# A change to a kernel

A Trainium2 kernel in raw Bass. Each change is traced through the code before it is run; then its result is given, and at the end why.

## The inputs

From the reference program:

~~~python
D_MODEL = 1024
BATCH = 1
SEQ = 1024
DEPTH = 1
ATTN_HEADS = 8
ATTN_HEAD_DIM = 64
ATTN_V_DIM = 2 * ATTN_HEAD_DIM
ATTN_WIDTH = ATTN_HEADS * 2 * ATTN_HEAD_DIM
Q_BLOCK = 128
CONV_WIDTH = 512
CONV_K = 3
POOL_WINDOWS = (2, 4, 8, 16)
POOL_GROUP = 128
POOL_WIDTH = POOL_GROUP * len(POOL_WINDOWS)
N_BRANCH = 3
D_FF = -(-8 * D_MODEL // (3 * 256)) * 256
EPS = 1e-6
OFF_Q = 0
OFF_K = OFF_Q + ATTN_WIDTH
OFF_V = OFF_K + ATTN_WIDTH
OFF_CB = OFF_V + ATTN_WIDTH
OFF_CC = OFF_CB + CONV_WIDTH
OFF_CH = OFF_CC + CONV_WIDTH
OFF_POOL = OFF_CH + CONV_WIDTH
OFF_GATE = OFF_POOL + POOL_WIDTH
IN_COLS = OFF_GATE + N_BRANCH * D_MODEL
kernel_name = "hybrid_diffattn_conv_pool_gated"
_drawn_inputs = setup_inputs
def setup_inputs(seed: int = 0) -> dict:
    key = jax.random.key(seed)
    ks = jax.random.split(key, 24)
    f32 = jnp.float32
    nrm = lambda k, shape, fan_in: jax.random.normal(k, shape, f32) * fan_in ** -0.5
    gain = lambda k, shape: 1.0 + 0.02 * jax.random.normal(k, shape, f32)
    L, D = DEPTH, D_MODEL
    return {
        "x": jax.random.normal(ks[0], (BATCH, SEQ, D), f32),
        "g_pre_mix": gain(ks[1], (L, D)),
        "w_in": nrm(ks[2], (L, D, IN_COLS), D),
        "b_gate": 0.02 * jax.random.normal(ks[3], (L, N_BRANCH * D), f32),
        "lambda_q1": 0.1 * jax.random.normal(ks[4], (L, ATTN_HEAD_DIM), f32),
        "lambda_k1": 0.1 * jax.random.normal(ks[5], (L, ATTN_HEAD_DIM), f32),
        "lambda_q2": 0.1 * jax.random.normal(ks[6], (L, ATTN_HEAD_DIM), f32),
        "lambda_k2": 0.1 * jax.random.normal(ks[7], (L, ATTN_HEAD_DIM), f32),
        "subln_g": gain(ks[8], (L, ATTN_V_DIM)),
        "w_attn_proj": nrm(ks[9], (L, ATTN_WIDTH, D), ATTN_WIDTH),
        "conv_w": nrm(ks[10], (L, CONV_K, CONV_WIDTH), CONV_K),
        "w_conv_proj": nrm(ks[11], (L, CONV_WIDTH, D), CONV_WIDTH),
        "pool_w": nrm(ks[12], (L, len(POOL_WINDOWS), POOL_GROUP, POOL_GROUP), POOL_GROUP),
        "pool_scale": 1.0 + 0.1 * jax.random.normal(ks[13], (L, POOL_WIDTH), f32),
        "w_pool_proj": nrm(ks[14], (L, POOL_WIDTH, D), POOL_WIDTH),
        "w_out": nrm(ks[15], (L, D, D), D),
        "g_post_mix": gain(ks[16], (L, D)),
        "g_pre_ffn": gain(ks[17], (L, D)),
        "w_gate_up": nrm(ks[18], (L, D, 2 * D_FF), D),
        "w_down": nrm(ks[19], (L, D_FF, D), D_FF),
        "g_post_ffn": gain(ks[20], (L, D)),
    }
def setup_inputs(seed=0):
    import zlib
    import numpy as np
    out = dict(_drawn_inputs(seed))
    spreads = {}
    factors = {'b_gate': 8.0,
     'lambda_k1': 4.161,
     'lambda_q2': 4.429,
     'subln_g': 6.254,
     'g_post_mix': 3.472,
     'g_pre_ffn': 3.462,
     'g_post_ffn': 18.538,
     'pool_scale': 2.692}
    for name, (base, spread) in spreads.items():
        noise = np.random.default_rng([zlib.crc32(name.encode()), seed]).standard_normal(out[name].shape)
        drawn = base * np.exp(spread * noise) if base else spread * noise
        out[name] = __import__('jax').numpy.asarray(drawn.astype(out[name].dtype))
    for name, factor in factors.items():
        out[name] = (out[name] * factor).astype(out[name].dtype)
    return out
~~~

## The kernel

This version passes the check below. Parts that the changes do not touch are left out, as marked.

~~~python
import math
from contextlib import ExitStack, contextmanager
import concourse.bass as bass
from concourse import mybir
F32 = mybir.dt.float32
F32R = mybir.dt.float32r
ALU = mybir.AluOpType
ACT = mybir.ActivationFunctionType
AX_X = mybir.AxisListType.X
P = 128
HALF = 512
EPS = 1e-6
MASKED = -1e30
WINDOWS = (2, 4, 8, 16)
HH, LL = 0, 1
PASSES = ((HH, HH), (HH, LL), (LL, HH))
class Count:
    def __init__(self):
        self.first, self.step, self.turn = 0, 0, 0
    def at(self, plus=0):
        v = self.first + plus
        return self.turn * self.step + v if self.step else v
    def slot(self, ring, plus=0):
        assert self.step % ring == 0
        return (self.first + plus) % ring
    def rounds(self, ring, plus=0):
        v = (self.first + plus) // ring
        return self.turn * (self.step // ring) + v if self.step else v
    def next(self, by=1):
        self.first += by
@contextmanager
def turns(eng, n, advance):
    before = {c: c.first for c in advance}
    with eng.Fori(0, n) as turn:
        for c, step in advance.items():
            c.step, c.turn = step, turn
        yield turn
        for c, step in advance.items():
            assert c.first - before[c] == step, (c.first - before[c], step)
            c.first, c.step, c.turn = before[c] + n * step, 0, 0
def wait_for(eng, sem, value):
    if not isinstance(value, int) or value > 0:
        eng.wait_ge(sem, value)
def wait_apart(eng, passed, sem, value):
    wait_for(eng, sem, value)
    if not isinstance(value, int):
        eng.sem_inc(passed, 1)
def build(nc, x, g_pre_mix, w_in, b_gate, lambda_q1, lambda_k1, lambda_q2, lambda_k2, subln_g,
          w_attn_proj, conv_w, w_conv_proj, pool_w, pool_scale, w_pool_proj, w_out, g_post_mix,
          g_pre_ffn, w_gate_up, w_down, g_post_ffn, out):
    _, S, D = x.shape
    HD = lambda_q1.shape[1]
    HV = 2 * HD
    HEADS = w_attn_proj.shape[1] // HV
    CW = conv_w.shape[2]
    CT = CW // P
    KT = D // P
    TT = S // P
# ... lines 59 to 62 left out
    assert S == D == 2 * HALF and KT == TT == HEADS == 8 and HV == P and CT == len(WINDOWS) == 4 and FC == 11
    OFF_Q, OFF_K, OFF_V = 0, D, 2 * D
    OFF_CB = 3 * D
# ... lines 66 to 74 left out
    with ctx:
        def sem(name):
            return ctx.enter_context(nc.semaphore(name))
# ... lines 78 to 81 left out
        RF = R2 + 65536
        RRAW = RF + 32768
# ... lines 84 to 88 left out
        def at(name, shape, dt, offset):
            return nc.alloc_sbuf_tensor_at(name, shape, dt, offset=offset)
# ... lines 91 to 96 left out
        w_o = at("w_o", [P, 2, KT, D], F32R, R2)
# ... lines 98 to 100 left out
        w_d = at("w_d", [P, 2, 2, 2, D], F32R, R2)
        ff_sum = at("ff_sum", [P, TT, D], F32, R2 + 32768)
        w_v = at("w_v", [P, 2, KT, D], F32R, R2)
        qt = at("qt", [P, 2, 2, S], F32R, R2)
        kt = at("kt", [P, 2, 2, S], F32R, R2 + 16384)
        vh = at("vh", [P, 2, 2, TT, HV], F32R, R2 + 32768)
        pt = at("pt", [P, 2, 2, TT, P], F32R, R2 + 49152)
        ya = at("ya", [P, 2, HEADS, S], F32R, R2)
# ... lines 109 to 120 left out
        x_pair = [at(f"x_pair{b}", [P, KT, 2 * P], F32, RF + 16384 + 8192 * b) for b in range(2)]
        x_b1 = at("x_b1", [P, HALF], F32, RF)
        x_a1 = at("x_a1", [P, HALF], F32, RF + 2048)
        x_a2 = at("x_a2", [P, HALF], F32, RF + 4096)
        conv_in = at("conv_in", [P, 2, 2 + S], F32, RF + 6144)
        stage = at("stage", [P, 2, S], F32, RM)
        x_raw = {name: at(f"x_raw_{name}", [P, 4, P], F32, RM + 8192 + 2048 * j)
                 for j, name in enumerate(("T1", "T2", "T3", "T4"))}
# ... lines 129 to 139 stand in the diff
        u_row = at("u_row", [P, 2, HV], F32, RF + 28672 + 2048)
        merged = at("merged", [P, KT, S], F32, RF)
        T_SLOTS = ("T3", "B11", "B21", "T2", "T4", "B22", "T1")
        t_op = {name: at(f"t_op_{name}", [P, 2, 4, P], F32R, RF + 4096 * j if j < 6 else RT)
                for j, name in enumerate(T_SLOTS)}
        pair = [at(f"pair{b}", [P, KT, 2 * P], F32, (RF + 24576, RRAW)[b]) for b in range(2)]
        raw_down = at("raw_down", [P, 2, 1024], F32, RF + 24576)
# ... lines 147 to 158 left out
        g_post_mix_b = at("g_post_mix_b", [P, D], F32, RM)
        g_pre_ffn_b = at("g_pre_ffn_b", [P, D], F32, RM + 4096)
        x1 = at("x1", [P, 2, D], F32, RM + 8192)
        row = at("row", [P, D], F32, RT)
        silu = at("silu", [P, S], F32, RM)
        hf_raw = at("hf_raw", [P, S], F32, RM + 4096)
        g_post_ffn_b = at("g_post_ffn_b", [P, D], F32, RM)
# ... lines 166 to 169 left out
        out_t = at("out_t", [P, TT, D], F32, RF)
# ... lines 171 to 177 left out
        g_sub = const("g_sub", [P, HV])
# ... lines 179 to 192 left out
        ps = ctx.enter_context(nc.psum_tensor("ps", [P, 8, 512], F32))
        TB = (4, 5)
# ... lines 195 to 201 stand in the diff
        conv_dram = nc.dram_tensor("conv_scratch", (CW, S), F32).ap()
        u_dram = nc.dram_tensor("u_scratch", (4 * P, S), F32).ap()
        hf_dram = nc.dram_tensor("hf_scratch", (FF, S), F32).ap()
# ... lines 205 to 208 left out
        evacuated = [sem(f"evacuated{i}") for i in range(4)]
# ... lines 210 to 218 left out
        squared, rstd_ready, rows_ready = sem("squared"), sem("rstd_ready"), sem("rows_ready")
        sp_passed, act_passed, pool_passed = sem("sp_passed"), sem("act_passed"), sem("pool_passed")
# ... lines 221 to 227 stand in the diff
        u_lo_ready, u_ready = sem("u_lo_ready"), sem("u_ready")
        pv_done, o_squared, o_scaled, y_ready = sem("pv_done"), sem("o_squared"), sem("o_scaled"), sem("y_ready")
        y_stored = [sem(f"y_stored{i}") for i in range(2)]
# ... lines 231 to 276 left out
        for j in (0, 2):
            XQ += [("U", OFF_POOL + j * P, j * P), ("G", OFF_GATE + D + j * P, D + j * P)]
        XQ += [("G", OFF_GATE + D + j * P, D + j * P) for j in (4, 6, 8, 10)]
# ... lines 280 to 288 left out
        def part_of(buf, c, half, pad=0):
# ... lines 290 to 304 left out
        def wait_evacuated(eng, g, plus=0):
            eng.wait_ge(evacuated[g.slot(4, plus)], g.rounds(4, plus + 4))
        block = ctx.enter_context(nc.Block())
        @block.sync
        def _(sp):
            n = Count()
            def load(src, cols=P):
                slot = n.slot(2)
                wait_apart(sp, sp_passed, w_lo, n.at(-1))
# ... lines 314 to 316 left out
                sp.dma_start(dst, src).then_inc(raw_landed[slot], 16)
                n.next()
            def tile_of(w, first, cols=P):
                return w[0].rearrange("(k p) c -> p k c", p=P)[:, :, bass.ds(first, cols)]
            def v_tile(m):
                k, c = v_part(m)
                return w_in[0, 0:D, OFF_V + c.start:OFF_V + c.stop].rearrange("(k p) c -> p k c", p=P)[:, k, :]
            for m in range(KT):
                sp.dma_start(first_tile(m).rearrange("p (k c) -> p k c", c=HALF), v_tile(m))\
                    .then_inc(first_landed[m], 16)
                if m == 3:
                    sp.dma_start(x_tile[:, 1, :], x[0, P:2 * P, :]).then_inc(x_first[1], 16)
# ... lines 329 to 332 left out
            with turns(sp, (HEADS - 2) // 2, {n: 4}) as it:
                for j in range(2):
                    load(tile_of(w_in, it * (2 * P) + (OFF_K + P * (2 + j))))
                    load(tile_of(w_in, it * (2 * P) + (OFF_Q + P * (2 + j))))
            for j in range(6):
# ... lines 338 to 344 stand in the diff
                    sp.wait_ge(xt_lo, 7 * (q - 1))
                sp.dma_start(x_pair[q % 2][:, :, :], tile_of(w_in, col, 2 * P)).then_inc(x_pair_landed[q % 2], 16)
            sp.wait_ge(x_products, made(NQ - 1, "P1"))
            for j in range(4, 8):
                load(tile_of(w_in, OFF_GATE + 2 * D + P * j))
            for m in range(KT):
# ... lines 351 to 353 left out
                if m == 5:
                    for b in range(4):
                        sp.wait_ge(conv_stored[b], 16 * 2)
# ... lines 357 to 368 left out
            quad = Count()
            def load_pair(b, first, col):
                if not first:
                    wait_apart(sp, sp_passed, t_lo, quad.at(-1) * 7)
                sp.dma_start(pair[b][:, :, :], tile_of(w_gate_up, col, 2 * P)).then_inc(pair_landed[b], 16)
                quad.next()
            sp.wait_ge(m_lo, TT)
# ... lines 376 to 378 left out
            sp.wait_ge(w_lo, n.at())
            load_pair(1, True, 2 * P + FF)
            with turns(sp, FC - 2, {quad: 2}) as it:
                load_pair(0, False, it * (2 * P) + 4 * P)
                load_pair(1, False, it * (2 * P) + (4 * P + FF))
            def load_down(src):
                slot = n.slot(2)
                wait_apart(sp, sp_passed, w_lo, n.at(-1))
                sp.dma_start(raw_down[:, slot, :], src).then_inc(raw_landed[slot], 16)
                n.next()
            stored = Count()
            def down_chunk(c):
                for f in range(2):
                    load_down(w_down[0, bass.ds(c * (2 * P) + P * f, P), :])
                for b in range(4):
                    wait_apart(sp, sp_passed, hf_stored[b], stored.at(1) * 16)
                stored.next()
                for f in range(2):
                    load_down(hf_dram[bass.ds(c * (2 * P) + P * f, P), :])
            sp.wait_ge(t_lo, 7 * (QUADS - 1))
            for f in range(2):
                load_down(w_down[0, P * f:P * (f + 1), :])
            sp.wait_ge(first_stored, 32)
            for f in range(2):
                load_down(hf_dram[P * f:P * (f + 1), :])
            with turns(sp, FC - 1, {n: 4, stored: 1}) as it:
                down_chunk(it + 1)
            for i in range(TT):
                sp.wait_ge(out_ready, i + 1)
                sp.dma_start(out[0, P * i:P * (i + 1), :], out_t[:, i, :]).then_inc(out_stored, 16)
            sp.wait_ge(out_stored, 16 * TT)
        @block.gpsimd
        def _(pool):
            x_h = x[0]
            step, g = Count(), Count()
            def did(ins):
                ins.then_inc(pool_step, 1)
                step.next()
                pool.wait_ge(pool_step, step.at())
            def rstd_of(b, kind):
                pool.wait_ge(half_ready, 1)
                did(pool.tensor_scalar(rstd[:, b, kind:kind + 1], ssq[:, b, kind:kind + 1], 1.0 / D, EPS,
# ... lines 421 to 428 left out
                pool.dma_start(lam_in[:, n, :], lam[0, :].partition_broadcast(P)).then_inc(lam_landed, 16)
            pool.dma_start(g_sub[:, :], subln_g[0, :].partition_broadcast(P)).then_inc(lam_landed, 16)
# ... lines 431 to 438 stand in the diff
                wait_for(pool, rows_ready, i - 1)
                rstd_of(i % 2, 0)
# ... lines 441 to 449 left out
            for c in range(2):
                did(pool.memset(mask[:, c, :], 0.0))
                pool.affine_select(out=mask[:, c, :], in_=mask[:, c, :], compare_op=ALU.is_ge, fill=MASKED,
                                   base=0, pattern=[[-1, P]], channel_multiplier=1).then_inc(mask_ready, 1)
# ... lines 454 to 466 stand in the diff
                pool.dma_start(conv_k[:, k, :], conv_w[0, k].rearrange("(c p) -> p c", p=P),
                               allow_slow_non_contiguous=True).then_inc(small_landed, 16)
            pool.dma_start(scale_p[:, :], pool_scale[0].rearrange("(c p) -> p c", p=P),
                           allow_slow_non_contiguous=True).then_inc(small_landed, 16)
            t, heads_in, heads_out = Count(), Count(), Count()
            pool.sem_inc(y_free, 2)
            def norm(i):
                b = i % 2
                pool.wait_ge(o_squared, t.at(1))
                wait_apart(pool, pool_passed, y_ready, t.at(-1))
                did(pool.tensor_scalar(o_scale[:, b:b + 1], o_ssq[:, b:b + 1], 1.0 / HV, EPS, ALU.mult, ALU.add))
# ... lines 478 to 481 left out
            def store_y(par, h):
                pool.wait_ge(tr_free[1], heads_out.at(1) * (TT + TT // 2) + TT)
                pool.dma_start(y_dram[bass.ds(h, 1)].rearrange("a p c -> (a p) c"),
# ... lines 485 to 497 stand in the diff
                        pool.wait_ge(y_stored[1 - par], heads_out.rounds(2, 1) * 16)
                        pool.sem_inc(y_free, 1)
            head(0, 0, first=True)
            with turns(pool, (HEADS - 2) // 2, {t: 16, step: 32, heads_in: 2, heads_out: 2}) as it:
                head(1, it * 2 + 1)
                head(0, it * 2 + 2)
            head(1, HEADS - 1, last=True)
            norm(6)
            norm(7)
            store_y(1, HEADS - 1)
            def xn_whole(dst, kh, half):
                s = slice(HALF * half, HALF * (half + 1))
                pool.tensor_tensor(dst, xn[:, HH, 4 * kh:4 * kh + 4, s].bitcast(F32),
                                   xn[:, LL, 4 * kh:4 * kh + 4, s].bitcast(F32), ALU.add).then_inc(xs_added, 1)
            pool.wait_ge(gates_first, 2)
            pool.wait_ge(pv_done, HEADS * TT)
# ... lines 514 to 518 left out
            for m in (2, 3):
                for half in range(2):
                    gi = 2 * TT + 2 * (m - 2) + half
                    pool.wait_ge(evacuated[gi % 4], gi // 4 + 1)
# ... lines 523 to 525 left out
            pool.tensor_tensor(s_raw[4][:, LL], s_raw[4][:, HH], s_raw[2][:, LL], ALU.subtract).then_inc(xs_added, 1)
            for m in (4, 5):
                for half in range(2):
                    gi = 2 * TT + 2 * (m - 2) + half
                    pool.wait_ge(evacuated[gi % 4], gi // 4 + 1)
# ... lines 531 to 557 left out
            def gate_used(n):
                gi = G_ATTN + 2 * n + 1 + 2 * min(max(n - 2, 0), 4) if n < KT else G_CONV + 2 * (n - KT) + 1
                pool.wait_ge(evacuated[gi % 4], gi // 4 + 1)
            pool.wait_ge(x_products, 7 * NQ)
            for h in range(HEADS):
# ... lines 563 to 566 left out
            for j in range(4):
                for half in range(2):
                    gi = G_TAIL + 2 * j + half
                    pool.wait_ge(evacuated[gi % 4], gi // 4 + 1)
                pool.dma_start(gate_dram[2 * D + P * (4 + j):2 * D + P * (5 + j), :], stage[:, j % 2, :])\
# ... lines 572 to 598 left out
            tile = Count()
            def residual(b, i, last=False):
                wait_apart(pool, pool_passed, squared, tile.at(TT + 1))
                rstd_of(b, 1)
                pool.wait_ge(x1_ready, tile.at(1))
                pool.dma_start(x1_dram[bass.ds(i * P, P), :], x1[:, b, :]).then_inc(x1_stored[b], 16)
                wait_apart(pool, pool_passed, x1_squared, tile.at(1))
                rstd_of(b, 2)
                if not last:
                    pool.wait_ge(x1_stored[b], tile.rounds(2, 2) * 16)
                    pool.wait_ge(hn_rows, tile.at(1))
                    pool.dma_start(x1[:, b, :], x_h[bass.ds((i + 2) * P, P), :]).then_inc(x_landed[b], 16)
                tile.next()
            with turns(pool, (TT - 2) // 2, {tile: 2, step: 4}) as it:
# ... lines 613 to 617 left out
            pool.wait_ge(tr_free[0], TT + HEADS * TT + 4)
            pool.wait_ge(tr_free[1], TT + HEADS * (TT + TT // 2) + 4)
            def whole(dst, kh, half):
                s = slice(HALF * half, HALF * (half + 1))
                pool.tensor_tensor(dst, hn[:, HH, 4 * kh:4 * kh + 4, s].bitcast(F32),
                                   hn[:, LL, 4 * kh:4 * kh + 4, s].bitcast(F32), ALU.add).then_inc(s_added, 1)
            whole(s_raw[2][:, HH], 0, 0)
            whole(s_raw[4][:, HH], 1, 0)
            pool.wait_ge(tr_free[1], TT + HEADS * (TT + TT // 2) + TT)
# ... lines 627 to 629 left out
            pool.tensor_tensor(s_raw[4][:, LL], s_raw[4][:, HH], s_raw[2][:, LL], ALU.subtract).then_inc(s_added, 1)
# ... lines 631 to 635 left out
            hidden = Count()
            with turns(pool, FC - 1, {hidden: 4}) as it:
                for c, half in ((0, 0), (0, 1), (1, 1), (1, 0)):
                    wait_apart(pool, pool_passed, hidden_ready, hidden.at(1))
                    pool.dma_start(hf_dram[bass.ds(it * (2 * P) + (2 * P + P * c), P), HALF * half:HALF * (half + 1)],
# ... lines 641 to 652 left out
        def _(act):
            n, r, g, p = Count(), Count(), Count(), Count()
            tr = [Count(), Count()]
            junk = ps[:, 6:8, :].rearrange("p a b -> p (a b)")
            def copy(dst, src, **kw):
                return act.activation(dst, src, ACT.Copy, **kw)
            def split(dst, elems=1024, cols=0, free=None):
                slot = n.slot(2)
                act.wait_ge(raw_landed[slot], n.rounds(2, 2 - KT) * 16)
# ... lines 662 to 664 left out
                copy(dst, src.rearrange("p (k c) -> p k c", c=cols) if cols else src).then_inc(w_hi, 1)
# ... lines 666 to 671 left out
            def transposed_hi(b, dst, blocks=4):
                wait_apart(act, act_passed, tr_done[b], tr[b].at(1))
                copy(dst, ps[:, TB[b], 0:P * blocks].rearrange("p (k t) -> p k t", t=P)).then_inc(tr_hi, 1)
                tr[b].next()
# ... lines 676 to 690 left out
            for m in range(KT):
                k, c = v_part(m)
                act.wait_ge(first_landed[m], 16)
                copy(w_v[:, HH, k, c], first_tile(m).rearrange("p (k c) -> p k c", c=HALF)).then_inc(w_hi, 1)
# ... lines 695 to 699 left out
            for i in range(TT):
# ... lines 701 to 706 left out
                if i == 3:
                    act.wait_ge(lam_dots, 2)
# ... lines 709 to 718 stand in the diff
                     scale=(1.0, HD ** -0.5)[which]).then_inc(proj_hi, 1)
                p.next()
            def raw_gates(which, half):
                act.wait_ge(proj_done, p.at(1))
                copy(gates_raw[:, which, HALF * half:HALF * (half + 1)], ps[:, PROJ_BANK, :]).then_inc(proj_lo, 1)
                p.next()
            def first_gates():
                act.wait_ge(diff_ready, HEADS * TT)
# ... lines 727 to 731 left out
            def sigmoid_half(dst, bias_col):
                wait_apart(act, act_passed, groups_done, g.at(1))
                act.activation(dst, ps[:, g.slot(4), :], ACT.Sigmoid, bias=bias_col)\
                    .then_inc(evacuated[g.slot(4)], 1)
# ... lines 736 to 739 left out
            def tokens(buf, m):
                return lambda half: buf[:, bass.ds(m, 1), HALF * half:HALF * (half + 1)]\
# ... lines 742 to 750 left out
            def take_u_lo(i):
                act.wait_ge(pv_done, t.at(-1))
                wait_for(act, u_ready, t.at(-2))
                copy(u_lo[:, :], ps[:, U_BANK, HV:2 * HV]).then_inc(u_lo_ready, 1)
# ... lines 755 to 761 left out
            def y_hi(par, i):
                if i == 0:
# ... lines 764 to 774 stand in the diff
                    before = (i - 1) % TT
                    for b in range(before // 4 + 1):
# ... lines 777 to 782 left out
                    split_ring((proj_done, p.at()))
                    first_gates()
# ... lines 785 to 792 stand in the diff
                        else:
                            proj_hi_of(1 - par, i // 4, i // 2 % 2)
# ... lines 795 to 798 left out
                if lag < 3 and not (first and i < 2):
                    square_o((i - 2) % TT)
# ... lines 801 to 813 stand in the diff
            for i in range(TT):
                step_of(1, i, last=True)
# ... lines 816 to 826 left out
            pr, sums_n = Count(), Count()
            def x_hi_of(name, q, summed=False):
# ... lines 829 to 834 left out
                copy(x_op[name][:, HH], src).then_inc(xt_hi, 1)
            def x_s_hi(kept):
                copy(s_op[kept][:, HH], s_raw[kept][:, LL]).then_inc(xs_hi, 1)
            def x_copy(dst, bank):
                copy(dst[:, :], ps[:, bank, :]).then_inc(x_copied, 1)
# ... lines 840 to 843 left out
            def direct_part(q):
# ... lines 845 to 856 left out
                else:
                    done = copy(part, src)
# ... lines 859 to 899 left out
            act.wait_ge(y_stored[0], 16 * HEADS // 2)
# ... lines 901 to 939 left out
            for m in range(KT):
# ... lines 941 to 943 left out
                if m < 4:
                    act.wait_ge(d_ready, 2 * m + 2)
                    copy(yp[:, HH, m, :], d_raw[:, :]).then_inc(d_hi, 1)
# ... lines 947 to 957 left out
            def merged_hi(i, newer=0):
                wait_apart(act, act_passed, groups_done, g.at(-newer))
                copy(ring[:, r.slot(2), HH, :].rearrange("p (k t) -> p k t", t=P),
                     merged[:, :, bass.ds(i * P, P)]).then_inc(m_hi, 1)
# ... lines 962 to 992 left out
            def silu_half(half):
                act.wait_ge(groups_done, g.at(1))
                act.activation(silu[:, HALF * half:HALF * (half + 1)], ps[:, g.slot(4), :], ACT.Silu)\
                    .then_inc(evacuated[g.slot(4)], 1)
# ... lines 997 to 999 left out
            def t_hi_of(name, b, summed=False):
# ... lines 1001 to 1006 left out
                copy(t_op[name][:, HH], src).then_inc(t_hi, 1)
            def bank_copy(dst, bank):
                copy(dst[:, :], ps[:, bank, :]).then_inc(copied, 1)
# ... lines 1010 to 1012 left out
            def ff_quad(kind, first=False, last=False):
# ... lines 1014 to 1028 left out
                if not last:
                    t_hi_of("T3", 1 - kind, True)
                    act.wait_ge(pair_landed[1 - kind], quad.rounds(2, 3) * 16)
# ... lines 1032 to 1057 left out
            def split_down(dst, free=None):
                slot = n.slot(2)
                act.wait_ge(raw_landed[slot], n.rounds(2, 2 - KT) * 16)
# ... lines 1061 to 1063 left out
                copy(dst, src if len(dst.shape) == 2 else src.rearrange("p (a c) -> p a c", a=2)).then_inc(w_hi, 1)
                n.next()
            def s_hi_of(kept):
                copy(s_op[kept][:, HH], s_raw[kept][:, LL]).then_inc(s_hi, 1)
# ... lines 1068 to 1096 left out
            with turns(act, FC - 3, {pr: 14, quad: 2, chunk: 1, sums_n: 8}):
# ... lines 1098 to 1108 left out
            with turns(act, (FC - 3) // 2, {n: 8, g: 4 * TT}):
# ... lines 1110 to 1122 left out
        def _(dve):
            n, r, g, p = Count(), Count(), Count(), Count()
            tr = [Count(), Count()]
            trs, step = Count(), Count()
            def did(ins):
                ins.then_inc(dve_step, 1)
                step.next()
                dve.wait_ge(dve_step, step.at())
            def lo(dst, src, hi):
                return dve.tensor_tensor(dst, src, hi.bitcast(F32), ALU.subtract)
            def split(buf, elems=1024, cols=0):
# ... lines 1134 to 1136 left out
                lo(buf(LL), src.rearrange("p (k c) -> p k c", c=cols) if cols else src, buf(HH)).then_inc(w_lo, 1)
# ... lines 1138 to 1142 left out
            def transposed_lo(b, buf, blocks=4):
                dve.wait_ge(tr_hi, trs.at(1))
                lo(buf(LL), ps[:, TB[b], 0:P * blocks].rearrange("p (k t) -> p k t", t=P), buf(HH))\
                    .then_inc(tr_free[b], 1)
                trs.next()
# ... lines 1148 to 1155 left out
            for m in range(KT):
                k, c = v_part(m)
                dve.wait_ge(w_hi, n.at(1))
                lo(w_v[:, LL, k, c], first_tile(m).rearrange("p (k c) -> p k c", c=HALF), w_v[:, HH, k, c])\
# ... lines 1160 to 1168 left out
            for i in range(TT):
# ... lines 1170 to 1182 left out
                if i == 4:
                    dve.wait_ge(lam_exps, 1)
# ... lines 1185 to 1191 stand in the diff
                buf, s = (kt, qt)[which], slice(HALF * half, HALF * (half + 1))
                dve.scalar_tensor_tensor(buf[:, par, LL, s], ps[:, proj_bank(first, half), :], (1.0, HD ** -0.5)[which],
# ... lines 1194 to 1204 stand in the diff
                did(dve.reciprocal(rsums[:, s, :], sums[:, s, :]))
                did(dve.tensor_scalar(d_scale[:, b:b + 1], sums[:, s, 0:1], rsums[:, s, 1:2], neg_lam[:, :],
# ... lines 1207 to 1222 left out
            def sum_u(i):
                dve.wait_ge(u_lo_ready, t.at(-1))
                dve.tensor_tensor(u_row[:, i % 2, :], ps[:, U_BANK, 0:HV], u_lo[:, :], ALU.add).then_inc(u_ready, 1)
            def y_lo(par, i):
                transposed_lo(1, lambda s: y_out[:, par, s, P * i:P * (i + 1)].rearrange("p (k t) -> p k t", t=P), 1)
            def step_of(par, i, lag=0, first=False, last=False):
# ... lines 1229 to 1241 left out
                if lag == 1:
                    split_next()
# ... lines 1244 to 1251 stand in the diff
                    sum_u((i - 2) % TT)
                if not (first and i < 4):
                    y_lo(par if i >= 4 else 1 - par, (i - 4) % TT)
# ... lines 1255 to 1268 stand in the diff
            for i in range(TT):
                step_of(1, i, last=True)
# ... lines 1271 to 1276 left out
            sums_n, t_n = Count(), Count()
# ... lines 1278 to 1287 left out
            def x_lo_of(name, q):
                dve.wait_ge(xt_hi, t_n.at(1))
                src = x_raw[name][:, :, :] if name in x_raw else corner(x_pair[q % 2], name)
                lo(x_op[name][:, LL], src, x_op[name][:, HH]).then_inc(xt_lo, 1)
                t_n.next()
            def x_s_lo(kept, n_hi):
                dve.wait_ge(xs_hi, n_hi)
                lo(s_op[kept][:, LL], s_raw[kept][:, LL], s_op[kept][:, HH]).then_inc(xs_lo, 1)
# ... lines 1296 to 1364 left out
            dve.wait_ge(pv_done, HEADS * TT)
            did(dve.tensor_tensor(s_raw[1][:, LL], xn[:, HH, 0:4, HALF:S].bitcast(F32),
                                  xn[:, LL, 0:4, HALF:S].bitcast(F32), ALU.add))
            split_next()
            dve.wait_ge(xs_added, 1)
            dve.tensor_tensor(s_raw[3][:, LL], s_raw[2][:, HH], s_raw[1][:, LL], ALU.subtract).then_inc(xs_summed, 1)
            dve.wait_ge(xs_summed, 1)
            dve.wait_ge(xs_added, 2)
            dve.tensor_tensor(s_raw[1][:, LL], s_raw[1][:, LL], s_raw[1][:, HH], ALU.add).then_inc(xs_summed, 1)
            x_s_lo(3, 1)
            dve.wait_ge(xs_summed, 2)
            dve.tensor_tensor(s_raw[2][:, LL], s_raw[1][:, LL], s_raw[2][:, HH], ALU.subtract).then_inc(xs_summed, 1)
            dve.wait_ge(x_pair_landed[0], 16)
            dve.wait_ge(y_stored[1], 16 * HEADS // 2)
# ... lines 1379 to 1420 left out
            def pool_out(c):
                for half in range(2):
                    dve.wait_ge(yp_hi, 2 * c + half + 1)
                    s = slice(HALF * half, HALF * (half + 1))
                    dve.scalar_tensor_tensor(yp[:, LL, c, s], ps[:, g.slot(4), :], scale_p[:, c:c + 1],
                                             yp[:, HH, c, s].bitcast(F32), ALU.mult, ALU.subtract)\
                        .then_inc(evacuated[g.slot(4)], 1)
# ... lines 1428 to 1431 left out
            for m in range(KT):
# ... lines 1433 to 1440 left out
                for half in range(2):
                    dve.wait_ge(groups_done, g.at(1))
                    s = slice(HALF * half, HALF * (half + 1))
                    dve.tensor_tensor(merged[:, m, s], gate[:, s], ps[:, g.slot(4), :], ALU.mult)\
                        .then_inc(evacuated[g.slot(4)], 1)
                    g.next()
                if m < 4:
                    dve.wait_ge(d_hi, m + 1)
                    lo(yp[:, LL, m, :], d_raw[:, :], yp[:, HH, m, :]).then_inc(d_lo, 1)
# ... lines 1450 to 1457 left out
            for j in range(KT):
# ... lines 1459 to 1461 left out
                for turn, (m1, half) in enumerate(order):
# ... lines 1463 to 1470 left out
                    dve.tensor_tensor(gated[:, turn % 2, :], gate[:, s], ps[:, g.slot(4), :], ALU.mult)\
                        .then_inc(evacuated[g.slot(4)], 1)
# ... lines 1473 to 1481 left out
            def residual(b, i, first=False, last=False):
# ... lines 1483 to 1487 left out
                for half in range(2):
                    s = slice(HALF * half, HALF * (half + 1))
                    dve.scalar_tensor_tensor(row[:, s], ps[:, g.slot(4), :], rstd[:, b, 1:2], g_post_mix_b[:, s],
                                             ALU.mult, ALU.mult).then_inc(evacuated[g.slot(4)], 1)
# ... lines 1492 to 1494 left out
                dve.wait_ge(x_landed[b], tile.rounds(2, TT) * 16)
# ... lines 1496 to 1514 left out
            def hidden(half, newer):
# ... lines 1516 to 1518 left out
                dve.tensor_tensor(hf_raw[:, s], silu[:, s], ps[:, g.slot(4), :], ALU.mult)\
                    .then_inc(evacuated[g.slot(4)], 1)
# ... lines 1521 to 1532 left out
            def t_lo_of(name, b):
                dve.wait_ge(t_hi, t_n.at(1))
                src = t_raw[name][:, :, :] if name in t_raw else corner(pair[b], name)
                lo(t_op[name][:, LL], src, t_op[name][:, HH]).then_inc(t_lo, 1)
# ... lines 1537 to 1555 left out
            def ff_quad(kind, first=False, last=False):
                alpha, beta, gamma = BANKS[kind]
                t_lo_of("T1", kind)
                if not last:
                    dve.wait_ge(pair_landed[1 - kind], quad.rounds(2, 3) * 16)
# ... lines 1561 to 1601 left out
            def s_lo_of(kept, n_hi):
                dve.wait_ge(s_hi, n_hi)
                lo(s_op[kept][:, LL], s_raw[kept][:, LL], s_op[kept][:, HH]).then_inc(s_lo, 1)
            g.next()
            dve.wait_ge(groups_done, G_FFN)
            dve.wait_ge(tr_free[0], TT + HEADS * TT + TT)
# ... lines 1608 to 1610 left out
            dve.tensor_tensor(s_raw[3][:, LL], s_raw[2][:, HH], s_raw[1][:, LL], ALU.subtract).then_inc(s_summed, 1)
            dve.wait_ge(s_summed, 1)
            dve.wait_ge(s_added, 3)
            dve.tensor_tensor(s_raw[1][:, LL], s_raw[1][:, LL], s_raw[1][:, HH], ALU.add).then_inc(s_summed, 1)
# ... lines 1615 to 1617 left out
            dve.tensor_tensor(s_raw[2][:, LL], s_raw[1][:, LL], s_raw[2][:, HH], ALU.subtract).then_inc(s_summed, 1)
# ... lines 1619 to 1657 left out
            def add_down(par, first=False):
                for i in range(TT):
                    for half in range(2):
# ... lines 1661 to 1666 left out
                        done.then_inc(evacuated[g.slot(4)], 1)
# ... lines 1668 to 1684 left out
            for i in range(TT):
                for half in range(2):
                    dve.wait_ge(groups_done, g.at(1))
                    f = ff_sum[:, i, HALF * half:HALF * (half + 1)]
                    dve.tensor_tensor(f, f, ps[:, g.slot(4), :], ALU.add).then_inc(evacuated[g.slot(4)], 1)
# ... lines 1690 to 1697 left out
        def _(pe):
            n, r, g, p = Count(), Count(), Count(), Count()
            tr = [Count(), Count()]
# ... lines 1701 to 1716 left out
            def transpose_rows(b, src, blocks=4):
                wait_for(pe, tr_free[b], tr[b].at())
# ... lines 1719 to 1721 left out
                tr[b].next()
# ... lines 1723 to 1755 left out
            t = Count()
            heads_v = Count()
# ... lines 1758 to 1783 left out
            def diff_transposed(i):
                pe.wait_ge(diff_ready, t.at())
                for b in range(i // 4 + 1):
                    blocks = min(4, i + 1 - 4 * b)
# ... lines 1788 to 1794 stand in the diff
                wait_for(pe, u_ready, t.at(-2))
                for k in range(i + 1):
                    pe.matmul(ps[:, U_BANK, 0:2 * HV], pt[:, i % 2, HH, k, :], vh[:, par, :, k, :],
                              start=k == 0, stop=k == i, skip_group_check=True)
                    last = pe.matmul(ps[:, U_BANK, 0:HV], pt[:, i % 2, LL, k, :], vh[:, par, HH, k, :],
                                     start=False, stop=k == i, skip_group_check=True)
                last.then_inc(pv_done, 1)
# ... lines 1802 to 1804 left out
            def step_of(par, i, lag=0, first=False, last=False):
# ... lines 1806 to 1816 left out
                if lag == 1:
                    pe.wait_ge(exp_done, 2 * HEADS * TT)
# ... lines 1819 to 1833 left out
            with turns(pe, (HEADS - 2) // 2, {n: 4, p: 8, t: 16, tr[0]: 16, tr[1]: 24, heads_v: 2}):
# ... lines 1835 to 1839 left out
            r.next(2 * HEADS + 2)
# ... lines 1841 to 1851 left out
            def x_product(bank, name, block, opens=False):
                for k in range(4):
                    for a, b in PASSES:
                        last = pe.matmul(ps[:, bank, :], x_op[name][:, a, k, :], block(b, k),
                                         start=opens and (k, a, b) == (0, HH, HH),
                                         stop=(k, a, b) == (3, LL, HH), skip_group_check=True)
# ... lines 1858 to 1889 left out
            for b in range(2):
                pe.wait_ge(tr_free[b], tr[b].at())
# ... lines 1892 to 1907 left out
            pe.wait_ge(y_landed, 16 * HEADS)
# ... lines 1909 to 1949 left out
            for b in range(2):
                pe.wait_ge(tr_free[b], tr[b].at())
# ... lines 1952 to 2060 left out
~~~

## The check

Each version is built for the chip and then run in the instruction-level simulator with its race detector on. The run must end, and the outputs must be finite and agree with the reference within bounds. A version can fail by a data race, a semaphore race, a deadlock, NaN or inf, wrong values, a read of memory that it has not written, or a refusal by the build. The simulator fills memory that was never written with NaN and refuses most reads of bytes that still belong to an earlier tile.

## Change 1, to the kernel above

~~~diff
--- before.py
+++ after.py
@@ -129,11 +129,10 @@
         x_tile = at("x_tile", [P, 2, D], F32, RF)
         xs_tile = at("xs_tile", [P, 2, D], F32, RF + 8192)
         g_pre_mix_b = at("g_pre_mix_b", [P, D], F32, RF + 16384)
-        v_out = at("v_out", [P, 2, 2, HALF], F32, RF + 20480)
+        v_out = at("v_out", [P, 2, 2, HALF], F32R, RF + 20480)
         e_t = at("e_t", [P, 2, 2, S], F32, RF)
         diff = at("diff", [P, 2, S], F32, RF + 16384)
         gates_raw = at("gates_raw", [P, 2, S], F32, R2 + 16384)
-        v_raw = at("v_raw", [P, TT, HV], F32, RF + 24576)
         y_row = at("y_row", [P, 2, HV], F32, RF + 28672)
         junk_o = at("junk_o", [P, HV], F32, RF + 28672 + 1024)
         u_lo = at("u_lo", [P, HV], F32, RF + 28672 + 1536)
@@ -195,7 +194,7 @@
         U_BANK, PROJ_BANK = 6, 7
         def proj_bank(first, part):
             return (U_BANK, PROJ_BANK)[part % 2] if first else PROJ_BANK
-        v_dram = nc.dram_tensor("v_scratch", (S, D), F32).ap()
+        v_dram = nc.dram_tensor("v_scratch", (2, S, D), F32).ap()
         y_dram = nc.dram_tensor("y_scratch", (HEADS, P, 2 * S), F32).ap()
         x1_dram = nc.dram_tensor("x1_scratch", (S, D), F32).ap()
         gate_dram = nc.dram_tensor("gate_scratch", (3 * D, S), F32).ap()
@@ -221,7 +220,8 @@
         pool_step, dve_step = sem("pool_step"), sem("dve_step")
         v_stored = [sem(f"v_stored{i}") for i in range(4)]
         lam_dots, lam_exps = sem("lam_dots"), sem("lam_exps")
-        v_landed, v_hi, v_lo = sem("v_landed"), sem("v_hi"), sem("v_lo")
+        v_landed = [sem(f"v_landed{i}") for i in range(2)]
+        v_high = sem("v_high")
         proj_done, proj_hi, proj_lo = sem("proj_done"), sem("proj_hi"), sem("proj_lo")
         scores_done, max_ready, exp_done = sem("scores_done"), sem("max_ready"), sem("exp_done")
         diff_ready = sem("diff_ready")
@@ -338,7 +338,8 @@
                 load(tile_of(w_in, OFF_GATE + P * j))
             for q, (kind, col, _) in enumerate(XQ):
                 if q < 2:
-                    sp.wait_ge(v_lo, HEADS)
+                    for b in range(2):
+                        sp.wait_ge(v_landed[b], 32 * HEADS // 2)
                     sp.wait_ge(tr_free[0], TT + HEADS * TT)
                     sp.wait_ge(tr_free[1], TT + HEADS * (TT + TT // 2))
                 else:
@@ -431,8 +432,9 @@
             def store_v(i):
                 for half in range(2):
                     wait_evacuated(pool, g)
-                    pool.dma_start(v_dram[P * i:P * (i + 1), HALF * half:HALF * (half + 1)], v_out[:, i % 2, half, :])\
-                        .then_inc(v_stored[2 * (i % 2) + half], 16)
+                    for a in range(2):
+                        pool.dma_start(v_dram[a, P * i:P * (i + 1), HALF * half:HALF * (half + 1)],
+                                       v_out[:, a, half, :].bitcast(F32)).then_inc(v_stored[2 * a + half], 16)
                     g.next()
             for i in range(TT):
                 pool.wait_ge(squared, i + 1)
@@ -454,13 +456,14 @@
                 pool.wait_ge(mask_ready, c + 1)
             store_v(TT - 2)
             store_v(TT - 1)
-            def load_v(h):
-                pool.dma_start(v_raw[:, :, :],
-                               v_dram.rearrange("(t p) c -> p t c", p=P)[:, :, bass.ds(h * HV, HV)])\
-                    .then_inc(v_landed, 16)
+            def load_v(par, h):
+                for a in range(2):
+                    pool.dma_start(vh[:, par, a].bitcast(F32),
+                                   v_dram[a].rearrange("(t p) c -> p t c", p=P)[:, :, bass.ds(h * HV, HV)])\
+                        .then_inc(v_landed[par], 16)
             for b in range(4):
-                pool.wait_ge(v_stored[b], 16 * TT // 2)
-            load_v(0)
+                pool.wait_ge(v_stored[b], 16 * TT)
+            load_v(0, 0)
             pool.dma_start(bias_g[:, :], b_gate[0].rearrange("(m p) -> p m", p=P),
                            allow_slow_non_contiguous=True).then_inc(small_landed, 16)
             for k in range(3):
@@ -485,13 +488,13 @@
                                y_out[:, par].rearrange("p s t -> p (s t)").bitcast(F32)).then_inc(y_stored[par], 16)
                 heads_out.next()
             def head(par, h, first=False, last=False):
-                if not last:
-                    pool.wait_ge(v_lo, heads_in.at(1))
-                    load_v(h + 1)
-                    heads_in.next()
                 for i in range(TT):
                     if not (first and i < 2):
                         norm((i - 2) % TT)
+                    if i == 2 and not last:
+                        wait_apart(pool, pool_passed, pv_done, heads_in.at() * TT)
+                        load_v(1 - par, h + 1)
+                        heads_in.next()
                     if i == 5 and not first:
                         store_y(1 - par, h - 1)
                     if i == 7 and not first:
@@ -709,10 +712,11 @@
                     act.activation(lam_exp[:, :], lam_dot[:, :], ACT.Exp).then_inc(lam_exps, 1)
                 for half in range(2):
                     act.wait_ge(groups_done, g.at(1))
-                    wait_for(act, v_stored[2 * (i % 2) + half], 16 * (i // 2))
-                    copy(v_out[:, i % 2, half, :], ps[:, g.slot(4), :]).then_inc(evacuated[g.slot(4)], 1)
+                    for a in range(2):
+                        wait_for(act, v_stored[2 * a + half], 16 * i)
+                    copy(v_out[:, HH, half, :], ps[:, g.slot(4), :]).then_inc(v_high, 1)
                     g.next()
-            t, heads_in, heads_out = Count(), Count(), Count()
+            t, heads_out = Count(), Count()
             def proj_hi_of(par, which, half, first=False):
                 act.wait_ge(proj_done, p.at(1))
                 copy((kt, qt)[which][:, par, HH, HALF * half:HALF * (half + 1)], ps[:, proj_bank(first, half), :],
@@ -764,11 +768,6 @@
                     heads_out.next()
                     act.wait_ge(y_free, heads_out.at())
                 transposed_hi(1, y_out[:, par, HH, P * i:P * (i + 1)].rearrange("p (k t) -> p k t", t=P), 1)
-            def split_v(par):
-                act.wait_ge(v_landed, heads_in.at(1) * 16)
-                wait_for(act, pv_done, heads_in.at(-1) * TT)
-                copy(vh[:, par, HH], v_raw[:, :, :]).then_inc(v_hi, 1)
-                heads_in.next()
             def step_of(par, i, lag=0, first=False, last=False):
                 if lag < 2 and not (first and i < 1):
                     wait_for(act, pv_done, t.at(-2))
@@ -785,8 +784,6 @@
                 if not lag:
                     if i in (2, 6):
                         split_ring((proj_done, p.at()))
-                    if i == 4 and not last:
-                        split_v(1 - par)
                     if i % 2 == 1:
                         if last:
                             raw_gates(i // 4, i // 2 % 2)
@@ -801,13 +798,12 @@
                 t.next()
             for half in range(2):
                 proj_hi_of(0, 0, half, first=True)
-            split_v(0)
             split_ring((proj_done, p.at()))
             for half in range(2):
                 proj_hi_of(0, 1, half, first=True)
             for i in range(TT):
                 step_of(0, i, first=True)
-            with turns(act, (HEADS - 2) // 2, {n: 4, r: 4, p: 8, t: 16, tr[0]: 16, tr[1]: 24, heads_in: 2, heads_out: 2}):
+            with turns(act, (HEADS - 2) // 2, {n: 4, r: 4, p: 8, t: 16, tr[0]: 16, tr[1]: 24, heads_out: 2}):
                 for par in (1, 0):
                     for i in range(TT):
                         step_of(par, i)
@@ -1185,7 +1181,13 @@
                     did(dve.tensor_tensor(neg_lam[:, :], lam_exp[:, 1:2], lam_exp[:, 0:1], ALU.subtract))
                     did(dve.tensor_scalar(neg_lam[:, :], neg_lam[:, :], -LAMBDA_INIT, None, ALU.add))
                     did(dve.tensor_scalar(g_sub[:, :], g_sub[:, :], 1.0 - LAMBDA_INIT, None, ALU.mult))
-                g.next(2)
+                for half in range(2):
+                    dve.wait_ge(v_high, 2 * i + half + 1)
+                    for b in range(2):
+                        wait_for(dve, v_stored[2 * b + half], 16 * i)
+                    lo(v_out[:, LL, half, :], ps[:, g.slot(4), :], v_out[:, HH, half, :])\
+                        .then_inc(evacuated[g.slot(4)], 1)
+                    g.next()
             t = Count()
             def proj_lo_of(par, which, half, first=False):
                 dve.wait_ge(proj_hi, p.at(1))
@@ -1194,11 +1196,6 @@
                                          buf[:, par, HH, s].bitcast(F32), ALU.mult, ALU.subtract)\
                     .then_inc(proj_lo, 1)
                 p.next()
-            heads_in = Count()
-            def split_v(par):
-                dve.wait_ge(v_hi, heads_in.at(1))
-                lo(vh[:, par, LL], v_raw[:, :, :], vh[:, par, HH]).then_inc(v_lo, 1)
-                heads_in.next()
             def difference(i):
                 w, s, b = P * (i + 1), i % 4, i % 2
                 dve.wait_ge(exp_done, t.at(1) * 2)
@@ -1244,8 +1241,6 @@
                 if not lag:
                     if i in (2, 6):
                         split_next()
-                    if i == 4 and not last:
-                        split_v(1 - par)
                     if i % 2 == 1 and not last:
                         proj_lo_of(1 - par, i // 4, i // 2 % 2)
                 if lag < 3 and not (first and i < 2):
@@ -1255,14 +1250,13 @@
                 t.next()
             for half in range(2):
                 proj_lo_of(0, 0, half, first=True)
-            split_v(0)
             split_next()
             for half in range(2):
                 proj_lo_of(0, 1, half, first=True)
             dve.wait_ge(mask_ready, 2)
             for i in range(TT):
                 step_of(0, i, first=True)
-            with turns(dve, (HEADS - 2) // 2, {n: 4, r: 4, p: 8, t: 16, trs: 40, step: 48, heads_in: 2}):
+            with turns(dve, (HEADS - 2) // 2, {n: 4, r: 4, p: 8, t: 16, trs: 40, step: 48}):
                 for par in (1, 0):
                     for i in range(TT):
                         step_of(par, i)
@@ -1788,7 +1782,7 @@
                     transpose_rows(b, diff[:, i % 2, HALF * b:HALF * b + P * blocks], blocks)
             def weighted_values(par, i, newer):
                 if i == 0:
-                    pe.wait_ge(v_lo, heads_v.at(1))
+                    pe.wait_ge(v_landed[par], heads_v.rounds(2, 2) * 32)
                     heads_v.next()
                 for b in range(i // 4 + 1):
                     pe.wait_ge(tr_free[b], tr[b].at(-newer[b]))
~~~

### Trace

1. The diff, hunk by hunk.
 - `v_out` becomes F32R at the same address; `v_raw` goes.
 - `v_dram` gains a leading dimension of 2.
 - `v_landed` becomes two semaphores; `v_hi` and `v_lo` give way to `v_high`.
 - SP waits `v_landed[b]` at `32 * HEADS // 2` instead of `v_lo`.
 - `store_v` issues two DMAs per half, indexed by part `a`, not by tile parity.
 - `load_v(par, h)` writes `vh` directly; the store wait becomes `16 * TT`.
 - `head` moves the load to `i == 2` behind `pv_done`.
 - ACT copies V to `v_out[:, HH]` and counts `v_high`; its `split_v` and `heads_in` go.
 - DVE writes `v_out[:, LL]` and raises `evacuated`; its `split_v` goes.
 - PE waits `v_landed[par]` instead of `v_lo`.

2. Bytes. `v_out` is 2·2·512·4 = 8192 bytes, RF+20480 to RF+28672. HH is RF+20480 to RF+24576, LL is RF+24576 to RF+28672. Formerly the first index was tile parity, so two tiles fitted; now one does. `diff` is 2·1024·4 = 8192 bytes from RF+16384, so `diff[:, 1]` is RF+20480 to RF+24576: exactly the HH part. `e_t` ends at RF+16384 and misses `v_out`.

3. Reuse of `v_out` between tiles. ACT, tile i: `wait_for(act, v_stored[2 * a + half], 16 * i)` for both a. Each tile adds 16 to each of the four semaphores. Tile 0 waits for nothing, tile 3 for 48, tile 7 for 112, so the stores of tiles 0 to 6 have landed. DVE waits for the same counts before LL. The Trainium skill, on DMA, says that a completed multiple of 16 means that the data has landed. At most one DMA per semaphore is in flight, because tile i is not written until tile i-1 is stored. Reuse inside the V loop is sound.

4. Does the new chain order the store itself? ACT's `then_inc(v_high, 1)` gives 2i+half+1, DVE waits `2 * i + half + 1`, and its `lo(...)` raises `evacuated`, on which `store_v` waits. Both parts are written by then, and the PSUM bank is released after both readers. `g.next()` twice equals the old `g.next(2)`. The F32R output and the `bitcast(F32)` DMA are 4 bytes on each side. Closed by the `lo` line.

5. Could the single buffer deadlock? ACT's copy of tile i now needs the store of tile i-1, one tile sooner than before. Pool's place for that store and ACT's place for the squares lie in omitted lines (441-449, 701-706). If the store of i-1 stands in Pool's pass i+1, behind `squared` at i+2, ACT must square tile i+1 before copying V of tile i. The deciding lines are left out, so this stays a possibility only.

6. `load_v(0, 0)` into `vh[:, 0]`, RF apart, at R2+32768: it overlaps `w_v`, which spans 65536 bytes from R2. Are PE's reads of `w_v` finished? Pool waits all four `v_stored` for 128, which follow `evacuated`, `v_high` and `groups_done` for every V group. Those reads are finished.

7. Later loads. Head 0, i=2: `heads_in.at()` is 0, no wait, and `vh[:, 1]` has no earlier V reader. Head 1: the wait is `pv_done` 8, so head 0 has finished with `vh[:, 0]`, which head 2 takes. Head 6: 48, then head 7 goes into `vh[:, 1]`. Each load adds 32; PE's `heads_v.rounds(2, 2) * 32` is 32, 32, 64, 64 up to 128, 128. No load of the same parity overlaps a wait, since it needs the previous reader's `pv_done`. SP's 128 per semaphore matches four loads each. The count of `heads_in` is 1 + 6 = 7, with 2 per turn.

8. The removed block: which orderings went with `split_v(0)`? Formerly ACT waited `v_landed`, whose DMA Pool issued after all `v_stored`, and DVE waited `v_hi` before its first `proj_lo_of(0, 1, ...)` and before `step_of(0, 0)`. So DVE could not write `diff` until every V store had finished reading `v_out`. That wait is gone from both engines. What takes its place?

9. By hand for the first head. DVE leaves the V loop at i=7 with `v_stored[0]` known only to be 112, that is tile 6 stored. Tile 7's store waits for `evacuated`, which DVE itself has just raised; its DMA still has to read `v_out[:, 0, 0]`, RF+20480 onward. DVE then meets `proj_hi` in `proj_lo_of`, `split_next`, `dve.wait_ge(mask_ready, 2)`, and `exp_done` in `difference`. `proj_hi` comes from ACT after PE. `exp_done` comes from ACT after PE's scores.

10. Does any of these imply `v_stored` 128? `mask_ready` is raised by Pool's `affine_select`, and Pool issues `store_v(TT - 2)` and `store_v(TT - 1)` after that loop, so no. ACT's last waits on `v_stored` are at 112 too. `y_free` is raised by Pool after the 128 wait, but ACT meets it only in `y_hi`, for a block that DVE handles from i=4 (`first and i < 4`). Pool's `norm(0)` is behind `o_squared`, after `pv_done`.

11. PE does wait `v_landed[0]`, which implies 128, but at `weighted_values(0, 0)`. That product needs `pt` of row block 0, so it follows `difference(0)` and its transposes. `difference(1)` waits `exp_done` at `t.at(1) * 2` = 4, the exponentials of block 1. ACT's `wait_for(act, pv_done, t.at(-2))` at step 1 asks for -1, no wait. So the printed waits let `difference(1)` run before any `pv_done`. It fills `diff[:, 1]`, as `transpose_rows(b, diff[:, i % 2, ...])` shows: columns 0 to 255 are RF+20480 to RF+21504, the bytes of `v_out[:, HH, 0, 0:256]`.

12. Consequence: DVE's write and the tile 7 store's read share bytes with no semaphore between them. An issued DMA has not necessarily read its source, and nothing even makes Pool issue the store first. The body of `difference` and the head of DVE's `step_of` are partly omitted; the lines shown contain no wait that covers it.

13. SP's x loads: the lost `v_lo` wait guarded `v_raw`, which is gone; the `tr_free` waits still cover `diff` and `y_out`. `y_row`, `u_lo` and `u_row` start at RF+28672, clear of `v_out`.

14. Weighing. The V data path itself is consistent in counts, layout and values. The lost wait leaves `diff[:, 1]` unordered against the last HH store on every schedule, which a race detector should report early in head 0. The deadlock of step 5 would come earlier but rests on unseen lines, so it ranks second. The forecast is a data race on SBUF at RF+20480.

Verdict before the run: it fails with a data race (chance of passing: 10 in 100).

### Result

The version failed with a data race.

~~~text
RaceCondition: Single-core race (core 0)
WRITE(diff_99) without proper synchronization with prior op READ(v_out_97) that updates v_stored0 to 128, but this WRITE only waited on v_stored0 >= 112. The prior op is SDMA packets on SWDGE queue 0 (qPoolDynamic) engines 0,1,2,3,4,5,6,7,8,9,10,11,12,13,14,15 (#39 on engine 0).
Prior Instruction I-617 :  PL DMACopy wait:S[evacuated2]>=4 out=[dt.float32@v_scratch_set+917504:[[1024, 128], [1, 512]]] in=[dt.float32@v_out_97_set:[[2048, 128], [1, 512]]] queue=qPoolDynamic mode=Copy oob_is_err=True cce_op=AluOpType.bypass single_packet=False ant_dge_precooked=False  update:S[v_stored0]+=16
Current Instruction I-3868 : DVE TensorScalarPtr wait:S[dve_step]>=11 out=[dt.float32@diff_99_set+1024:[[2048, 128], [1, 256]]] in=[dt.float32@e_t_98_set+3072:[[4096, 128], [1, 256]], dt.float32@d_scale_160_set+1:[[2, 128], [1, 1]], dt.float32@e_t_98_set+2048:[[4096, 128], [1, 256]]] op0=AluOpType.mult reverse0=False op1=AluOpType.add reverse1=False apply_transpose=False is_tensor_scalar_addr=False is_scalar_tensor_tensor=True is_tensor_tensor_scan=False negate_second_output=False  update:S[diff_ready]++1
~~~

## Trying a fix

Step 12 found this: `diff_99` is its `diff[:, 1]` write (I-3868), `v_out_97` the tile 7 HH store (I-617), raising `v_stored0` to 128 against DVE's 112. DVE must wait for both HH stores, `v_stored[0]` and `v_stored[1]`, before its first `difference`.

~~~diff
--- before.py
+++ after.py
@@ -1255,4 +1255,6 @@
                 proj_lo_of(0, 1, half, first=True)
             dve.wait_ge(mask_ready, 2)
+            for half in range(2):
+                dve.wait_ge(v_stored[half], 16 * TT)
             for i in range(TT):
                 step_of(0, i, first=True)
~~~

At 128 every HH store has landed, so `diff[:, 1]` can no longer overwrite its source. The LL part lies beyond `diff` and is next reused by `x_pair`, behind `v_landed`. Pool issues the last stores after `evacuated` and the mask, neither of which needs a later DVE step, so no wait cycle appears. A second race in left-out lines, or a fault in the moved `load_v`, remains the main risk; the printed counts there agree. Chance of passing: 86 in 100.

The patched version passed the check.

The run confirms that DVE's two waits close the race, and no second fault appears in the simulator; the patched version was not run on a chip. It cures the fault and keeps the change whole. It gives up the overlap of `difference(0)`, which writes only `diff[:, 0]`, with the last HH stores. DVE's `step_of` at `i == 1` of the first head would also serve. The try's "must" is too strong for the second store. Before the first `sum_u`, at step 2, DVE writes at most columns 0 to 255 of `diff[:, 1]`, which only the `v_stored[0]` store reads. That `sum_u` waits for `u_lo_ready`, which follows `pv_done`, PE's wait on `v_landed[0]` and so Pool's waits for all four stores at 128. By the printed code the wait on `v_stored[1]` is therefore not needed; the two waits were not tested apart.

## Why change 1 failed

A compute write into bytes that a DMA reads must be ordered after that DMA's completion, for instance by a wait of its own engine or through other engines' waits. The Trainium skill's DMA page says that only the full increment shows that a DMA is done; for the tile 7 HH store of half 0 that is `v_stored[0]` at 128, and DVE had waited for 112. Before the change, ACT's `split_v(0)` waited for `v_landed`, whose DMA Pool issued only after all its store waits, and DVE's `split_v(0)` waited for `v_hi`. Without that order a chip could store difference values as V; how often is not run.

The trace in hindsight. The forecast was right, and for the right cause. Steps 8 to 11 decided it. One side claim, in step 13, is false; the verdict does not rest on it. Step 5's deadlock rested on left-out lines; the run got past the V loop, and the patched version, which keeps that loop, passed, so the doubt is settled: it has no such fault. Step 12 found no covering wait in the lines shown; the message shows that none hides in the omitted part of `difference` either. Step 13 is false where it says that the `tr_free` waits cover `y_out`: `tr_free[1]` counts DVE's writes of `y_out`, and `store_y(1, HEADS - 1)` waits for the same 104 as SP before it reads `y_out`. Whether `y_out` shares bytes with `x_pair` is not printed. The final ranking, race ahead of the unseen deadlock, held.

To carry over. When a change removes a load-and-split stage, list which later writers relied on its waits for earlier DMA reads of memory they reuse. For each, compare the last remaining wait value with the count that the final store reaches, and where it falls short, look for a chain through another engine's waits that still orders the write after that store.
